# A change to a kernel

A Trainium2 kernel in Tile. Each change is traced through the code before it is run; then its result is given, and at the end why.

## The inputs

From the reference program:

~~~python
D_MODEL = 2048
BATCH = 1
SEQ = 256
DEPTH = 1
HEAD_DIM = 128
MIX_WIDTH = D_MODEL
GDN_WIDTH = MIX_WIDTH // 2
MOBA_WIDTH = MIX_WIDTH - GDN_WIDTH
GDN_HEADS = GDN_WIDTH // HEAD_DIM
MOBA_HEADS = MOBA_WIDTH // HEAD_DIM
CONV_WIDTH = 4
GDN_CHUNK = 64
MOBA_BLOCK = 256
MOBA_TOPK = 3
MOBA_QCHUNK = 16
MEM_LEN = 256
MEM_HEADS = 4
MEM_WIDTH = MEM_HEADS * HEAD_DIM
D_FF = 4 * D_MODEL
NORM_EPS = 1e-6
IN_SPLITS = (GDN_WIDTH, GDN_WIDTH, GDN_WIDTH, GDN_WIDTH, GDN_HEADS, GDN_HEADS,
             MOBA_WIDTH, MOBA_WIDTH, MOBA_WIDTH)
IN_WIDTH = sum(IN_SPLITS)
kernel_name = 'hybrid_gdn_moba_block'
F32 = jnp.float32
_drawn_inputs = setup_inputs
def setup_inputs(seed: int = 0) -> dict:
    key = jax.random.key(seed)
    ks = jax.random.split(key, 24)
    nrm = lambda kk, shape, fan_in: jax.random.normal(kk, shape, F32) * fan_in ** -0.5
    gain = lambda kk, n: 1.0 + 0.02 * jax.random.normal(kk, (DEPTH, n), F32)
    dt = jnp.exp(jax.random.uniform(ks[5], (DEPTH, GDN_HEADS), F32, np.log(1e-3), np.log(1e-1)))
    return {
        'x': jax.random.normal(ks[0], (BATCH, SEQ, D_MODEL), F32),
        'mem': jax.random.normal(ks[1], (BATCH, MEM_LEN, D_MODEL), F32),
        'pre_mix_norm': gain(ks[2], D_MODEL),
        'w_in': nrm(ks[3], (DEPTH, D_MODEL, IN_WIDTH), D_MODEL),
        'conv_w': nrm(ks[4], (DEPTH, CONV_WIDTH, 3 * GDN_WIDTH), CONV_WIDTH),
        'a_log': jnp.log(jax.random.uniform(ks[6], (DEPTH, GDN_HEADS), F32, 1.0, 16.0)),
        'dt_bias': dt + jnp.log(-jnp.expm1(-dt)),
        'gdn_norm_w': gain(ks[7], HEAD_DIM),
        'w_out': nrm(ks[8], (DEPTH, MIX_WIDTH, D_MODEL), MIX_WIDTH),
        'post_mix_norm': gain(ks[9], D_MODEL),
        'pre_mem_norm': gain(ks[10], D_MODEL),
        'mem_kv_norm': gain(ks[11], D_MODEL),
        'w_mq': nrm(ks[12], (DEPTH, D_MODEL, MEM_WIDTH), D_MODEL),
        'w_mk': nrm(ks[13], (DEPTH, D_MODEL, MEM_WIDTH), D_MODEL),
        'w_mv': nrm(ks[14], (DEPTH, D_MODEL, MEM_WIDTH), D_MODEL),
        'w_mo': nrm(ks[15], (DEPTH, MEM_WIDTH, D_MODEL), MEM_WIDTH),
        'post_mem_norm': gain(ks[16], D_MODEL),
        'pre_mlp_norm': gain(ks[17], D_MODEL),
        'w_up': nrm(ks[18], (DEPTH, D_MODEL, D_FF), D_MODEL),
        'w_down': nrm(ks[19], (DEPTH, D_FF, D_MODEL), D_FF),
        'post_mlp_norm': gain(ks[20], D_MODEL),
    }
def setup_inputs(seed=0):
    import zlib
    import numpy as np
    out = dict(_drawn_inputs(seed))
    spreads = {}
    factors = {'gdn_norm_w': 4.431,
     'post_mix_norm': 3.825,
     'pre_mem_norm': 4.91,
     'mem_kv_norm': 3.389,
     'post_mem_norm': 45.393,
     'pre_mlp_norm': 51.857,
     'post_mlp_norm': 86.044}
    for name, (base, spread) in spreads.items():
        noise = np.random.default_rng([zlib.crc32(name.encode()), seed]).standard_normal(out[name].shape)
        drawn = base * np.exp(spread * noise) if base else spread * noise
        out[name] = __import__('jax').numpy.asarray(drawn.astype(out[name].dtype))
    for name, factor in factors.items():
        out[name] = (out[name] * factor).astype(out[name].dtype)
    return out
~~~

## The kernel

This version passes the check below.

~~~python
from contextlib import ExitStack
import concourse.bass as bass
import concourse.tile as tile
from concourse import mybir
from concourse._compat import with_exitstack
F32 = mybir.dt.float32
F32R = mybir.dt.float32r
I32 = mybir.dt.int32
AF = mybir.ActivationFunctionType
OP = mybir.AluOpType
AX = mybir.AxisListType
PSUM = bass.MemoryType.PSUM
DRAM = bass.MemoryType.DRAM
P = 128
T = 256
D = 2048
KT = 16
H = 8
HM = 4
EPS = 1e-6
QS = 128.0 ** -0.5
NEG = -1e30
RSQ = float(0x5F3759DF)
GH = 4 * (32 * T + 32)
NRAW, NHI, NLO, AHEAD = 3, 4, 4, 3
@with_exitstack
def layer(ctx, tc, xT, xn, memT, memn, cols, wab, win, wout, wmq, wmk, wmv, wmo, wup, wdn, wpost, out):
    nc = tc.nc
    V, S, G, TE = nc.vector, nc.scalar, nc.gpsimd, nc.tensor
    cp = ctx.enter_context(tc.tile_pool(name="cp", bufs=1))
    wp = ctx.enter_context(tc.tile_pool(name="wp", bufs=1))
    ap_ = ctx.enter_context(tc.tile_pool(name="act", bufs=1))
    sm = ctx.enter_context(tc.tile_pool(name="sm", bufs=1))
    ps = ctx.enter_context(tc.tile_pool(name="ps", bufs=1, space=PSUM))
    dr = ctx.enter_context(tc.tile_pool(name="dr", bufs=1, space=DRAM))
    def mm(o, l, r, start=True, stop=True, skip=False):
        TE.matmul(o, l, r, start=start, stop=stop, skip_group_check=skip)
    class Stream:
        def __init__(s, plan):
            s.units, s.done, s.pos, s.raw = [], [], 0, {}
            for n, (src, a, fine) in enumerate(plan):
                step = 1 if fine else a // 2
                s.units += [(n, src, a, k, step, fine) for k in range(0, a, step)]
        def emit(s):
            n, src, a, k, step, fine = s.units[len(s.done)]
            v = src.rearrange("p (a c) -> p a c", a=a)
            c = v.shape[2]
            if k == 0:
                s.raw[n] = wp.tile([P, a, c], F32, tag="wraw", name="wraw", bufs=NRAW)
                if not fine:
                    nc.sync.dma_start(s.raw[n], v)
            r = s.raw[n][:, k:k + step]
            if fine:
                nc.sync.dma_start(r, v[:, k:k + step])
            hi = wp.tile([P, step, c], F32R, tag="whi", name="whi", bufs=NHI)
            S.activation(hi, r, AF.Copy)
            lo = wp.tile([P, step, c], F32R, tag="wlo", name="wlo", bufs=NLO)
            V.tensor_tensor(lo, r, hi.bitcast(F32), OP.subtract)
            s.done.append([(hi[:, i], lo[:, i]) for i in range(step)])
        def next(s):
            while len(s.done) < min(s.pos + 1 + AHEAD, len(s.units)):
                s.emit()
            s.pos += 1
            u = s.done[s.pos - 1]
            s.done[s.pos - 1] = None
            return u
    bg = []
    def tick():
        for g in list(bg):
            if next(g, bg) is bg:
                bg.remove(g)
    def drain():
        while bg:
            tick()
    def mmps():
        return ps.tile([P, 512], F32, tag="mm", name="mm", bufs=4)
    def aux():
        return ps.tile([P, 512], F32, tag="ax", name="ax", bufs=3)
    def three(o, whi, wlo, act, k, first, last):
        mm(o, whi, act[0][k], start=first, stop=False)
        mm(o, whi, act[1][k], start=False, stop=False)
        mm(o, wlo, act[0][k], start=False, stop=last)
    def a_tile(act):
        o = mmps()[:, :T]
        k = 0
        while k < KT:
            for w in ws.next():
                three(o, *w, act, k, k == 0, k == KT - 1)
                k += 1
            tick()
        return o
    def a_group(act, order, pre=None):
        o = [mmps()[:, :T] for _ in range(4)]
        n = 0
        while n < KT:
            if pre:
                pre(n)
            for w in ws.next():
                for c in range(4):
                    cs = slice(c * P, (c + 1) * P)
                    three(o[c], w[0][:, cs], w[1][:, cs], act, order[n], n == 0, n == KT - 1)
                n += 1
            tick()
        return o
    def b_group(act, kts, last=False):
        o = [mmps() for _ in range(2)]
        def run(t, units, k):
            s = slice(t * P, (t + 1) * P)
            for w in units:
                kt = kts[k]
                f, l = k == 0, k == len(kts) - 1
                mm(o[t], act[0][kt][:, s], w[0], start=f, stop=False)
                mm(o[t], act[0][kt][:, s], w[1], start=False, stop=False)
                mm(o[t], act[1][kt][:, s], w[0], start=False, stop=l)
                k += 1
        k = 0
        while k < len(kts):
            w = ws.next()
            if last and k + 2 * len(w) == len(kts):
                w = w + ws.next()
            for t in range(2):
                run(t, w, k)
            k += len(w)
            tick()
        return o
    def rsqrt(y, a, tmp, half):
        V.tensor_scalar(y.bitcast(I32), a.bitcast(I32), -0.5, RSQ, OP.mult, OP.add)
        V.tensor_scalar(half, a, -0.5, None, OP.mult)
        for _ in range(3):
            V.tensor_tensor(tmp, y, y, OP.mult)
            V.tensor_tensor(tmp, tmp, half, OP.mult)
            V.scalar_tensor_tensor(y, tmp, 1.5, y, OP.add, OP.mult)
    def small(w, name):
        return sm.tile([P, w], F32, name=name, tag=name)
    def rstd_cols(ssq, name):
        r, a = small(2, name), small(2, "rsa")
        V.tensor_scalar(a, ssq, 1.0 / D, EPS, OP.mult, OP.add)
        rsqrt(r, a, small(2, "rst"), small(2, "rsh"))
        return r
    def row_bcast(r, name):
        dg = sm.tile([P, 2, P], F32, tag="diag", name="dg")
        pb = aux()
        for t in range(2):
            V.tensor_scalar(dg[:, t], ident, r[:, t:t + 1], None, OP.mult)
        for t in range(2):
            mm(pb[:, t * P:(t + 1) * P], ones, dg[:, t])
        b = sm.tile([P, T], F32, tag=name, name=name)
        S.activation(b, pb[:, :T], AF.Copy)
        return b
    def col_sum(sq, name):
        pc = aux()
        for t in range(2):
            mm(pc[:, t:t + 1], sq[:, t * P:(t + 1) * P], ones[:, 0:1])
        return rstd_cols(pc[:, 0:2], name)
    ctx.enter_context(tc.manual_schedule(engines={mybir.EngineType.PE}))
    ident = cp.tile([P, P], F32, name="ident")
    dist = cp.tile([P, 384], F32, name="dist")
    cmask = cp.tile([P, T], F32, name="cmask")
    ones = cp.tile([P, P], F32, name="ones")
    lm = cp.tile([P, 2, P], F32, name="lm")
    cl = cp.tile([P, 6 * KT + 96 + 3], F32, name="cl")
    S.dma_start(cl, cols)
    n_pre, n_post, n_pmem, n_kv, n_pomem, n_pmlp = [cl[:, i * KT:(i + 1) * KT] for i in range(6)]
    cw = cl[:, 96:192]
    gw = cl[:, 192:193]
    alog, dtb = cl[0:H, 193:194], cl[0:H, 194:195]
    def norm_split(act, xs, wcol, k):
        S.activation(act[0][k], xs, AF.Copy, scale=wcol[:, k:k + 1])
        V.scalar_tensor_tensor(act[1][k], xs, wcol[:, k:k + 1], act[0][k].bitcast(F32), OP.mult, OP.subtract)
    def xslot(name):
        hl = [ap_.tile([P, KT, T], F32R, tag="x" + i, name=name + i) for i in "hl"]
        return [[a[:, k] for k in range(KT)] for a in hl]
    plan = [(win[i], 4, i == 0) for i in range(4)]
    plan += [(win[i], KT, False) for i in range(4, 24)]
    plan += [(win[i], 4, False) for i in range(24, 32)]
    plan += [(win[i], KT, False) for i in range(32, 56)]
    plan += [(wout[i], 4, False) for i in range(16)]
    plan += [(wmk[i], KT, False) for i in range(HM)]
    plan += [(wmq[i], KT, False) for i in range(HM)]
    plan += [(wmv[i], 4, False) for i in range(4)]
    plan += [(wmo[i], 4, False) for i in range(4)]
    for half in range(2):
        plan += [(wup[32 * half + i], 4 if half == 0 and i < 4 else KT, False) for i in range(32)]
        plan += [(wdn[32 * half + i], 4, False) for i in range(32)]
    ws = Stream(plan)
    def prep(act, src, wcol, pool, q):
        xs = pool.tile([P, 4, T], F32, tag="xs", name="xs", bufs=2)
        nc.sync.dma_start(xs, src[q])
        for k in range(4):
            norm_split(act, xs[:, k], wcol, 4 * q + k)
    def stat_load(src, pool, name):
        ssq = small(2, name + "s")
        for t in range(2):
            xr = pool.tile([P, D], F32, tag="xr", name="xr", bufs=1)
            nc.sync.dma_start(xr, src[t])
            S.activation(xr, xr, AF.Square, accum_out=ssq[:, t:t + 1])
        return ssq
    hx = xslot("x0")
    with tc.tile_pool(name="ld", bufs=1) as ld:
        ii = ld.tile([P, 384], I32, name="ii")
        fi = ld.tile([P, 384], F32, name="fi")
        G.iota(ii[:, 0:128], pattern=[[1, 128]], base=0, channel_multiplier=-1)
        G.iota(ii[:, 128:384], pattern=[[1, 256]], base=-128, channel_multiplier=-1)
        xs0 = ld.tile([P, 4, T], F32, tag="xs", name="xs0", bufs=2)
        for k in range(4):
            S.dma_start(xs0[:, k], xT[0, :, k])
        def first(n):
            if n == 0:
                for k in range(4):
                    norm_split(hx, xs0[:, k], n_pre, k)
            if n % 4 == 0 and n < 12:
                prep(hx, xT, n_pre, ld, n // 4 + 1)
            if n == 12:
                V.tensor_copy(fi, ii)
                V.tensor_scalar(ident, fi[:, 0:128], 0.0, None, OP.is_equal)
                V.memset(ones, 1.0)
        o_first = a_group(hx, list(range(KT)), first)
        r0 = rstd_cols(stat_load(xn, ld, "x0"), "x0r")
        r0b = row_bcast(r0, "x0b")
        V.tensor_scalar(dist, fi, 0.0, NEG, OP.is_gt, OP.mult)
        V.scalar_tensor_tensor(dist, fi, 0.0, dist, OP.min, OP.add)
        V.memset(cmask[:, P:], 0.0)
        V.tensor_scalar(cmask[:, :P], fi[:, 0:128], 0.0, NEG, OP.is_lt, OP.mult)
        V.memset(lm, 0.0)
        V.memset(lm[32:64, 0, 0:32], 1.0)
        V.memset(lm[96:128, 0, 64:96], 1.0)
        V.memset(lm[64:128, 1, 0:64], 1.0)
    with tc.tile_pool(name="p1", bufs=1) as p1:
        def t1(shape=None, name="t1"):
            return p1.tile(shape or [P, T], F32, tag="t1", name=name, bufs=14)
        def t3(shape, name="t3"):
            return p1.tile(shape, F32, tag="t3", name=name, bufs=7)
        xcs = [p1.tile([P, 3 + T], F32, name=f"xc{i}", tag=f"xc{i}") for i in range(3)]
        for c in xcs:
            V.memset(c[:, 0:3], 0.0)
        count = [0]
        def conv_silu2(o, ch, dst):
            c = xcs[count[0] % 3]
            count[0] += 1
            V.tensor_tensor(c[:, 3:], o, r0b, OP.mult)
            y, th = t1(), t1()
            S.activation(y, c[:, 3:3 + T], AF.Copy, scale=cw[:, 4 * ch + 3:4 * ch + 4])
            for i in (2, 1, 0):
                V.scalar_tensor_tensor(y, c[:, i:i + T], cw[:, 4 * ch + i:4 * ch + i + 1], y, OP.mult, OP.add)
            S.activation(th, y, AF.Tanh, scale=0.5)
            V.scalar_tensor_tensor(dst, th, 1.0, y, OP.add, OP.mult)
        gscr = dr.tile([1, (H + 1) * GH], F32, name="gscr")
        GA = [p1.tile([P, 2, 384], F32, name=f"ga{h}", tag=f"ga{h}") for h in range(H)]
        ssk, ssqq, sso = small(16, "ssk"), small(16, "ssqq"), small(16, "sso")
        gcc, bec = small(16, "gcc"), small(16, "bec")
        rk, brk, bvk, cc = [small(16, n) for n in ("rk", "brk", "bvk", "cc")]
        gwh = small(1, "gwh")
        gd = dr.tile([1, H * T], F32, name="gd")
        rd = dr.tile([16, P], F32, name="rd")
        ab = p1.tile([40, T], F32, name="ab")
        kqs, vo = {}, {}
        def square_sums(x, dst, h):
            sq = t1()
            S.activation(sq, x, AF.Square)
            yield
            pc = aux()
            for b in range(2):
                mm(pc[:, b:b + 1], sq[:, b * P:(b + 1) * P], ones[:, 0:1])
            V.tensor_copy(dst[:, h::H], pc[:, 0:2])
        def ab_tile():
            raw = wp.tile([P, KT, 40], F32, tag="wraw", name="abraw", bufs=NRAW)
            nc.sync.dma_start(raw, wab.rearrange("p (k c) -> p k c", k=KT))
            hi = wp.tile([P, KT, 40], F32R, tag="whi", name="abh", bufs=NHI)
            S.activation(hi, raw, AF.Copy)
            lo = wp.tile([P, KT, 40], F32R, tag="wlo", name="abl", bufs=NLO)
            V.tensor_tensor(lo, raw, hi.bitcast(F32), OP.subtract)
            o = aux()[0:40, :T]
            for k in range(KT):
                three(o, hi[:, k], lo[:, k], hx, k, k == 0, k == KT - 1)
            return o
        def decays(o):
            V.memset(ab, 0.0)
            z, bb, e = t1([H, T]), t1([40, T]), t1([H, T])
            V.tensor_tensor(z, o[0:H], r0b[0:H], OP.mult)
            V.tensor_scalar(z, z, dtb, None, OP.add)
            V.tensor_tensor(bb[32:40], o[32:40], r0b[32:40], OP.mult)
            S.activation(bb[32:40], bb[32:40], AF.Tanh, scale=0.5)
            V.tensor_scalar(ab[32:40], bb[32:40], 0.5, 0.5, OP.mult, OP.add)
            V.tensor_scalar(e, z, -1.0, None, OP.mult)
            V.tensor_tensor(e, e, z, OP.min)
            ea = small(1, "ea")[0:H]
            S.activation(ea, alog, AF.Exp)
            S.activation(e, e, AF.Exp)
            S.activation(e, e, AF.Ln, bias=1.0)
            V.scalar_tensor_tensor(z, z, 0.0, e, OP.max, OP.add)
            V.tensor_scalar(z, z, ea, -1.0, OP.mult, OP.mult)
            for b in range(2):
                s = slice(b * P, (b + 1) * P)
                V.tensor_tensor_scan(ab[0:H, s], ones[0:H, 0:P], z[:, s], 0.0, OP.mult, OP.add)
            last = small(1, "gl")[0:H]
            V.tensor_copy(last, ab[0:H, P - 1:P])
            V.tensor_scalar(ab[0:H, 0:P], ab[0:H, 0:P], last, None, OP.subtract)
            G.dma_start(gd.rearrange("o (h t) -> (o h) t", h=H), ab[0:H])
            V.tensor_scalar(gwh, gw, 0.5, None, OP.mult)
            yield
            yield
            yield
            pt = aux()
            for b in range(2):
                TE.transpose(pt[:, b * 40:(b + 1) * 40], ab[:, b * P:(b + 1) * P], ident[0:40, 0:40])
            ptv = pt[:, 0:80].rearrange("p (b c) -> p b c", b=2)
            V.tensor_copy(gcc.rearrange("p (b h) -> p b h", b=2), ptv[:, :, 0:H])
            V.tensor_copy(bec.rearrange("p (b h) -> p b h", b=2), ptv[:, :, 32:40])
        def gram(h):
            kq = kqs[h]
            qs = square_sums(kq[:, 1], ssqq, h)
            next(qs)
            gr = t1()
            G.dma_start(gr, bass.AP(tensor=gd.tensor, offset=gd.offset + h * T, ap=[[0, P], [1, T]]))
            yield
            e = t3([P, 384])
            V.scalar_tensor_tensor(e[:, 0:T], gr, gcc[:, h:h + 1], cmask, OP.subtract, OP.min)
            V.scalar_tensor_tensor(e[:, T:], gr[:, P:], gcc[:, H + h:H + h + 1], cmask[:, 0:P], OP.subtract, OP.min)
            S.activation(e, e, AF.Exp)
            yield
            next(qs, None)
            g0, g1 = aux(), aux()
            mm(g0, kq[:, 0, 0:P], kq.rearrange("p a t -> p (a t)"))
            mm(g1[:, 0:T].rearrange("p (a t) -> p a t", a=2), kq[:, 0, P:T], kq[:, :, P:T])
            ga = GA[h]
            V.tensor_tensor(ga[:, :, 0:T], g0.rearrange("p (a t) -> p a t", a=2),
                            e[:, None, 0:T].to_broadcast([P, 2, T]), OP.mult)
            V.tensor_tensor(ga[:, :, T:], g1[:, 0:T].rearrange("p (a t) -> p a t", a=2),
                            e[:, None, T:].to_broadcast([P, 2, P]), OP.mult)
            for b in range(2):
                jk = t1([P, P])
                V.scalar_tensor_tensor(jk, ga[:, 0, 256 * b:256 * b + P], 1.0, ident, OP.mult, OP.mult,
                                       accum_out=ssk[:, b * H + h:b * H + h + 1])
            for b in range(2):
                G.dma_start(bass.AP(tensor=gscr.tensor, offset=gscr.offset + h * GH + b * P, ap=[[T, P], [1, P]]),
                            ga[:, 0, 256 * b:256 * b + P])
        tr = ap_.tile([P, 2, 16, P], F32, tag="yg", name="tr")
        G.memset(tr, 0.0)
        ntb = ap_.tile([64, 2, 32, 32], F32, tag="ym", name="ntb")
        pbm = p1.tile([P, 2, 1024], F32, tag="mv", name="pbk")
        def inverse():
            ssa = small(16, "ssa")
            V.tensor_scalar(ssa, ssk, 4 * EPS, None, OP.add)
            rsqrt(rk, ssa, small(16, "sst"), small(16, "ssh"))
            V.tensor_tensor(brk, bec, rk, OP.mult)
            V.scalar_tensor_tensor(cc, brk, -1.0, rk, OP.mult, OP.mult)
            V.tensor_scalar(bvk, brk, 0.5, None, OP.mult)
            yield
            ptc = aux()
            TE.transpose(ptc[0:16, 0:P], cc, ident)
            ccr = t1([16, P])
            V.tensor_copy(ccr, ptc[0:16, 0:P])
            ccd = dr.tile([16, P], F32, name="ccd")
            G.dma_start(ccd, ccr)
            nbk, tbk = ntb[:, 0], ntb[:, 1]
            pbk = pbm[0:64].rearrange("p a b -> p (a b)")[:, 0:1024].rearrange("p (a b) -> p a b", a=32)
            cbk = small(32, "cbk")[0:64]
            G.dma_start(cbk, bass.AP(tensor=ccd.tensor, offset=ccd.offset, ap=[[32, 64], [1, 32]]))
            for b in range(2):
                G.dma_start(nbk[32 * b:32 * b + 32],
                            bass.AP(tensor=gscr.tensor, offset=gscr.offset + b * P,
                                    ap=[[32 * T + 32, 32], [T, 32], [1, 32]]))
            V.memset(tbk, 0.0)
            V.memset(tbk.rearrange("p a b -> p (a b)")[:, 0::33], 1.0)
            yield
            yield
            V.tensor_tensor(nbk, nbk, cbk[:, None, :].to_broadcast([64, 32, 32]), OP.mult)
            for i in range(31):
                n, w = 31 - i, i + 1
                pr = pbk[:, 0:n, 0:w]
                V.tensor_tensor(pr, nbk[:, i, i + 1:32].unsqueeze(2).to_broadcast([64, n, w]),
                                tbk[:, i:i + 1, 0:w].to_broadcast([64, n, w]), OP.mult)
                V.tensor_tensor(tbk[:, i + 1:32, 0:w], tbk[:, i + 1:32, 0:w], pr, OP.add)
                if i % 3 == 2:
                    yield
            V.tensor_copy(pbk, tbk.rearrange("p a b -> p b a"))
            for x, src in enumerate((tbk, pbk)):
                sc = dr.tile([64, 1024], F32, name=f"sc{x}")
                G.dma_start(sc, src.rearrange("p a b -> p (a b)"))
                for g in range(4):
                    G.dma_start(tr[32 * g:32 * g + 32, x, :, 32 * g:32 * g + 32],
                                bass.AP(tensor=sc.tensor, offset=sc.offset + 1024 * g,
                                        ap=[[32, 32], [4096, 16], [1, 32]]))
            for _ in range(6):
                yield
            bg.extend(level(j) for j in range(0, 16, 4))
            for _ in range(5):
                yield
            for h in range(H):
                bg.append(delta_out(h))
                yield
                yield
                yield
        def level(j0):
            four = lambda p: p.rearrange("p (a b) -> p a b", a=4)
            for _ in range(j0 // 4):
                yield
            for l in range(2):
                py = aux()
                y = t3([P, 4, P])
                for j in range(4):
                    b, h = divmod(j0 + j, H)
                    mm(py[:, j * P:(j + 1) * P], GA[h][:, 0, 256 * b:256 * b + P], tr[:, 0, j0 + j])
                for j in range(4):
                    V.scalar_tensor_tensor(y[:, j], py[:, j * P:(j + 1) * P], cc[:, j0 + j:j0 + j + 1], lm[:, l],
                                           OP.mult, OP.mult)
                yield
                pr = aux()
                for j in range(4):
                    mm(pr[:, j * P:(j + 1) * P], y[:, j], tr[:, 1, j0 + j])
                if l == 0:
                    pt = aux()
                    for j in range(4):
                        mm(pt[:, j * P:(j + 1) * P], tr[:, 1, j0 + j], y[:, j])
                    V.tensor_tensor(tr[:, 0, j0:j0 + 4], tr[:, 0, j0:j0 + 4], four(pt), OP.add)
                V.tensor_tensor(tr[:, 1, j0:j0 + 4], tr[:, 1, j0:j0 + 4], four(pr), OP.add)
                yield
        def delta_out(h):
            vT = vo[h]
            pv = aux()
            vp = [t1([P, P]), t1([P, P])]
            for b in range(2):
                TE.transpose(pv[:, b * P:(b + 1) * P], vT[:, b * P:(b + 1) * P], ident)
            for b in range(2):
                S.activation(vp[b], pv[:, b * P:(b + 1) * P], AF.Copy, scale=bvk[:, b * H + h:b * H + h + 1])
            yield
            u = [t1([P, P]), t1([P, P])]
            pu = aux()
            mm(pu[:, 0:P], tr[:, 1, h], vp[0])
            S.activation(u[0], pu[:, 0:P], AF.Copy)
            yield
            px = aux()
            mm(px[:, 0:P], GA[h][:, 0, P:T], u[0])
            V.scalar_tensor_tensor(vp[1], px[:, 0:P], cc[:, H + h:H + h + 1], vp[1], OP.mult, OP.add)
            yield
            pu = aux()
            mm(pu[:, 0:P], tr[:, 1, H + h], vp[1])
            S.activation(u[1], pu[:, 0:P], AF.Copy)
            yield
            po = aux()
            mm(po[:, 0:P], u[0], GA[h][:, 1, 0:P])
            mm(po[:, P:T], u[0], GA[h][:, 1, P:T], stop=False)
            mm(po[:, P:T], u[1], GA[h][:, 1, T:], start=False)
            qs = square_sums(po[:, 0:T], sso, h)
            next(qs)
            ow = p1.tile([P, T], F32, tag="vo", name="ow", bufs=H)
            S.activation(ow, po[:, 0:T], AF.Copy, scale=gwh)
            vo[h] = ow
            yield
            next(qs, None)
            if h == H - 1:
                bg.append(gate_rows())
        def gate_rows():
            a, r = small(16, "ssa"), small(16, "ror")
            V.tensor_scalar(ssqq, ssqq, 4 * EPS, P * EPS, OP.add, OP.mult)
            V.scalar_tensor_tensor(a, sso, 1.0 / P, ssqq, OP.mult, OP.add)
            rsqrt(r, a, small(16, "sst"), small(16, "ssh"))
            yield
            ptc = aux()
            TE.transpose(ptc[0:16, 0:P], r, ident)
            rr = t1([16, P])
            V.tensor_copy(rr, ptc[0:16, 0:P])
            G.dma_start(rd, rr)
            for h in range(H):
                g = t1()
                G.dma_start(g.rearrange("p (b t) -> p b t", b=2),
                            bass.AP(tensor=rd.tensor, offset=rd.offset + h * P, ap=[[0, P], [H * P, 2], [1, P]]))
                V.tensor_tensor(vo[h], vo[h], g, OP.mult)
                if h % 2:
                    yield
        for j in range(2):
            kqs[j] = t3([P, 2, T])
            conv_silu2(o_first[2 * j], 8 + j, kqs[j][:, 0])
            conv_silu2(o_first[2 * j + 1], j, kqs[j][:, 1])
        bg.append(decays(ab_tile()))
        for h in range(2, H):
            kqs[h] = t3([P, 2, T])
            conv_silu2(a_tile(hx), 8 + h, kqs[h][:, 0])
            conv_silu2(a_tile(hx), h, kqs[h][:, 1])
            if h == 2:
                bg.append(gram(0))
                tick()
                bg.append(gram(1))
            bg.append(gram(h))
        for h in range(H):
            o = a_tile(hx)
            vo[h] = p1.tile([P, T], F32, tag="vo", name="vT", bufs=H)
            conv_silu2(o, 16 + h, vo[h])
            if h == 1:
                bg.append(inverse())
        mv = p1.tile([P, 2, 1024], F32, tag="mv", name="mv")
        for c in range(2):
            o = b_group(hx, list(range(KT)))
            for t in range(2):
                S.activation(mv[:, t, 512 * c:512 * (c + 1)], o[t], AF.Copy, scale=r0[:, t:t + 1])
        ym = ap_.tile([P, 2, H, T], F32R, tag="ym", name="ym")
        def moba(h, q, k):
            pS = aux()
            mm(pS[:, 0:P], q[:, 0:P], k[:, 0:P])
            mm(pS[:, P:384], q[:, P:T], k)
            s = t3([P, 384])
            V.scalar_tensor_tensor(s, dist, 2.0 ** -(h + 1), pS[:, 0:384], OP.mult, OP.add)
            mx, su, rs = [sm.tile([P, 2], F32, tag=i, name=i, bufs=2) for i in ("mx", "su", "rs")]
            blk = (slice(0, P), slice(P, 384))
            for t in range(2):
                V.tensor_reduce(mx[:, t:t + 1], s[:, blk[t]], AX.X, OP.max, negate=True)
            for t in range(2):
                S.activation(s[:, blk[t]], s[:, blk[t]], AF.Exp, bias=mx[:, t:t + 1], accum_out=su[:, t:t + 1])
            V.reciprocal(rs, su)
            for t in range(2):
                V.tensor_scalar(s[:, blk[t]], s[:, blk[t]], rs[:, t:t + 1], None, OP.mult)
            yield
            yield
            pP = aux()
            for c in (0, P, T):
                TE.transpose(pP[:, c:c + P], s[:, c:c + P], ident)
            pt = t3([P, 384])
            S.activation(pt, pP[:, 0:384], AF.Copy)
            yield
            po = aux()
            hs = slice(h * P, (h + 1) * P)
            mm(po[:, 0:P], mv[:, 0, hs], pt[:, 0:P])
            mm(po[:, P:T], mv[:, 0, hs], pt[:, P:T], stop=False)
            mm(po[:, P:T], mv[:, 1, hs], pt[:, T:384], start=False)
            S.activation(ym[:, 0, h], po[:, 0:T], AF.Copy)
            V.tensor_tensor(ym[:, 1, h], po[:, 0:T], ym[:, 0, h].bitcast(F32), OP.subtract)
        for h in range(H):
            o = a_tile(hx)
            q, k = t1(), t1()
            V.scalar_tensor_tensor(q, o, QS, r0b, OP.mult, OP.mult)
            o = a_tile(hx)
            V.tensor_tensor(k, o, r0b, OP.mult)
            bg.append(moba(h, q, k))
        yg = None
        zs = []
        def gated(h, z):
            V.tensor_tensor(z, vo[h], z, OP.mult)
            S.activation(yg[:, 0, h], z, AF.Copy)
            V.tensor_tensor(yg[:, 1, h], z, yg[:, 0, h].bitcast(F32), OP.subtract)
        for h in range(H):
            o = a_tile(hx)
            z, th = t1(), t1()
            V.tensor_tensor(z, o, r0b, OP.mult)
            S.activation(th, z, AF.Tanh, scale=0.5)
            V.scalar_tensor_tensor(z, th, 1.0, z, OP.add, OP.mult)
            if yg is None and not bg:
                yg = ap_.tile([P, 2, H, T], F32R, tag="yg", name="yg")
            zs.append((h, z))
            if yg is not None:
                for a in zs:
                    gated(*a)
                zs = []
        assert not bg and not zs
    xp = ctx.enter_context(tc.tile_pool(name="xp", bufs=1))
    x1 = xp.tile([P, KT, T], F32, tag="x1", name="x1")
    with ExitStack() as es:
        p2 = es.enter_context(tc.tile_pool(name="p2", bufs=1))
        for q in range(4):
            nc.sync.dma_start(x1[:, 4 * q:4 * q + 4], xT[q])
        ssr = small(8, "ssr")
        def stat_out(o, c, dst, copy):
            for t in range(2):
                jk = p2.tile([P, 512], F32, tag="jk", name="jk")
                S.activation(jk, o[t], AF.Square, accum_out=ssr[:, 4 * t + c:4 * t + c + 1])
                if c < 3:
                    copy(dst[:, t, 512 * c:512 * (c + 1)], o[t])
        def residual(src, last, wcol, ncol, act, name):
            ssq = small(2, "ssq")
            V.tensor_reduce(ssq, ssr.rearrange("p (t c) -> p t c", t=2), AX.X, OP.add)
            r = rstd_cols(ssq, name)
            acc = p2.tile([P, 2, T], F32, tag="acc", name="acc")
            for n, c in enumerate((3, 0, 1, 2)):
                m = [p2.tile([P, 512], F32, tag="mr", name="mr", bufs=5) for _ in range(2)]
                for t in range(2):
                    S.activation(m[t], last[t] if c == 3 else src[:, t, 512 * c:512 * (c + 1)], AF.Copy,
                                 scale=r[:, t:t + 1])
                for i in range(2):
                    yield
                    pT = aux()
                    for j in range(2):
                        for t in range(2):
                            TE.transpose(pT[:, j * T + t * P:j * T + (t + 1) * P],
                                         m[t][:, (2 * i + j) * P:(2 * i + j + 1) * P], ident)
                    for j in range(2):
                        k = 4 * c + 2 * i + j
                        V.scalar_tensor_tensor(x1[:, k], pT[:, j * T:(j + 1) * T], wcol[:, k:k + 1], x1[:, k],
                                               OP.mult, OP.add)
                        norm_split(act, x1[:, k], ncol, k)
                    k = 4 * c + 2 * i
                    if n + i == 0:
                        S.activation(acc, x1[:, k:k + 2], AF.Square)
                    else:
                        sq = p2.tile([P, 2, T], F32, tag="mr", name="sq", bufs=5)
                        S.activation(sq, x1[:, k:k + 2], AF.Square)
                        V.tensor_tensor(acc, acc, sq, OP.add)
            V.tensor_tensor(acc[:, 0], acc[:, 0], acc[:, 1], OP.add)
            yield
            yield
            rows.append(col_sum(acc[:, 0], name + "n"))
            yield
            rows[-1] = row_bcast(rows[-1], name + "nb")
        rows = []
        y = [[yg[:, i, k] for k in range(H)] + [ym[:, i, k] for k in range(H)] for i in range(2)]
        order = list(range(8, 16)) + list(range(8))
        mix = p2.tile([P, 2, D], F32, tag="mix", name="mix")
        hm = xslot("m0")
        ssm = []
        with tc.tile_pool(name="ld2", bufs=1) as ld2:
            def mem_in():
                for q in range(4):
                    prep(hm, memT, n_kv, ld2, q)
                    for _ in range(4):
                        yield
                ssm.append(rstd_cols(stat_load(memn, ld2, "mm"), "mmr"))
                yield
                yield
                ssm.append(row_bcast(ssm[0], "mmb"))
            bg.append(mem_in())
            for c in range(4):
                om = b_group(y, order)
                stat_out(om, c, mix, lambda d, s: S.activation(d, s, AF.Copy))
            assert not bg
        rm, rmb = ssm
        p2c = es.enter_context(tc.tile_pool(name="p2c", bufs=1))
        km = p2c.tile([P, HM, T], F32, name="km")
        yb = [ap_.tile([P, 2, H, T], F32R, tag=t, name="h1" + t) for t in ("yg", "ym")]
        h1 = [[a[:, i, k] for i in range(2) for k in range(H)] for a in yb]
        bg.append(residual(mix, om, n_post, n_pmem, h1, "x1"))
        next(bg[0])
        for h in range(HM):
            V.tensor_tensor(km[:, h], a_tile(hm), rmb, OP.mult)
        qm = p2c.tile([P, HM, T], F32, name="qm")
        vm = p2c.tile([P, 2, 512], F32, name="vm")
        chl = p2c.tile([P, 2, HM, T], F32R, name="chl")
        pts = {}
        def cross(h):
            pS = aux()
            for t in range(2):
                mm(pS[:, t * T:(t + 1) * T], qm[:, h, t * P:(t + 1) * P], km[:, h])
            s = p2.tile([P, 2, T], F32, tag="mr", name="cs", bufs=5)
            mx, su, rs = [sm.tile([P, 2], F32, tag=i, name=i, bufs=2) for i in ("mx", "su", "rs")]
            V.tensor_reduce(mx, pS.rearrange("p (a b) -> p a b", a=2), AX.X, OP.max, negate=True)
            for t in range(2):
                S.activation(s[:, t], pS[:, t * T:(t + 1) * T], AF.Exp, bias=mx[:, t:t + 1], accum_out=su[:, t:t + 1])
            V.reciprocal(rs, su)
            for t in range(2):
                V.tensor_scalar(s[:, t], s[:, t], rs[:, t:t + 1], None, OP.mult)
            yield
            yield
            pP = aux()
            for m in range(2):
                for t in range(2):
                    TE.transpose(pP[:, m * T + t * P:m * T + (t + 1) * P], s[:, t, m * P:(m + 1) * P], ident)
            pts[h] = p2c.tile([P, 2, T], F32, tag="cpt", name="cpt", bufs=HM)
            S.activation(pts[h], pP.rearrange("p (a b) -> p a b", a=2), AF.Copy)
        om = [a_tile(h1) for _ in range(2)]
        assert not bg
        for h in range(HM):
            if h > 1:
                om.append(a_tile(h1))
            V.scalar_tensor_tensor(qm[:, h], om[h], QS, rows[0], OP.mult, OP.mult)
            if h:
                bg.append(cross(h - 1))
        bg.append(cross(HM - 1))
        o = b_group(hm, list(range(KT)))
        for t in range(2):
            S.activation(vm[:, t], o[t], AF.Copy, scale=rm[:, t:t + 1])
        assert not bg
        for h in range(HM):
            po = aux()
            for m in range(2):
                mm(po[:, 0:T], vm[:, m, h * P:(h + 1) * P], pts[h][:, m], start=m == 0, stop=m == 1)
            S.activation(chl[:, 0, h], po[:, 0:T], AF.Copy)
            V.tensor_tensor(chl[:, 1, h], po[:, 0:T], chl[:, 0, h].bitcast(F32), OP.subtract)
        ch = [[chl[:, i, k] for k in range(HM)] for i in range(2)]
        ca = p2.tile([P, 2, D], F32, tag="mix", name="ca")
        for c in range(4):
            om = b_group(ch, list(range(HM)))
            stat_out(om, c, ca, V.tensor_copy)
        h2 = xslot("h2")
        res = residual(ca, om, n_pomem, n_pmlp, h2, "x2")
        next(res)
        next(res)
        x2n = None
        def step(n):
            if n % 2 == 0:
                next(res, None)
        o_first = a_group(h2, list(range(12, 16)) + list(range(12)), step)
        for _ in res:
            pass
    p3 = ctx.enter_context(tc.tile_pool(name="p3", bufs=1))
    x2n = p3.tile([P, 2, D], F32, name="x2n")
    ssf = small(8, "ssf")
    r2b = rows[1]
    def natural():
        for t in range(2):
            for c in range(4):
                px = aux()
                for i in range(4):
                    TE.transpose(px[:, i * P:(i + 1) * P], x1[:, 4 * c + i, t * P:(t + 1) * P], ident)
                S.activation(x2n[:, t, 512 * c:512 * (c + 1)], px, AF.Copy)
                yield
    for half in range(2):
        pc = [ap_.tile([P, 2, 8, T], F32R, tag=t, name="f" + t) for t in ("yg", "ym")]
        pc += [p3.tile([P, 2, 8, T], F32R, tag="fp", name="fp", bufs=2) for _ in range(2)]
        f = [[pc[k // 8][:, i, k % 8] for k in range(32)] for i in range(2)]
        def up_out(o, j):
            t = p3.tile([P, T], F32, tag="ft", name="ft", bufs=3)
            V.tensor_tensor(t, o, r2b, OP.mult)
            V.scalar_tensor_tensor(t, t, 0.0, t, OP.max, OP.mult)
            S.activation(f[0][j], t, AF.Copy)
            V.tensor_tensor(f[1][j], t, f[0][j].bitcast(F32), OP.subtract)
        j = 0
        if half == 0:
            for o in o_first:
                up_out(o, j)
                j += 1
            bg.append(natural())
        while j < 32:
            up_out(a_tile(h2), j)
            j += 1
        if half == 0:
            fd = xp.tile([P, 2, D], F32, tag="x1", name="fd")
        else:
            wrow = ap_.tile([P, D], F32, tag="xl", name="wrow")
            nc.sync.dma_start(wrow, bass.AP(tensor=wpost.tensor, offset=wpost.offset, ap=[[0, P], [1, D]]))
        for c in range(4):
            o = b_group(f, list(range(32)), last=half == 1 and c == 3)
            cs = slice(512 * c, 512 * (c + 1))
            for t in range(2):
                if half == 0:
                    S.activation(fd[:, t, cs], o[t], AF.Copy)
                else:
                    V.tensor_tensor(fd[:, t, cs], fd[:, t, cs], o[t], OP.add)
                    jk = p3.tile([P, 512], F32, tag="fj", name="fj")
                    S.activation(jk, fd[:, t, cs], AF.Square, accum_out=ssf[:, 4 * t + c:4 * t + c + 1])
                    V.tensor_tensor(fd[:, t, cs], fd[:, t, cs], wrow[:, cs], OP.mult)
    for t in range(2):
        ssq, a, r = small(1, f"fs{t}"), small(1, f"fa{t}"), small(1, f"fr{t}")
        V.tensor_reduce(ssq, ssf[:, 4 * t:4 * t + 4], AX.X, OP.add)
        V.tensor_scalar(a, ssq, 1.0 / D, EPS, OP.mult, OP.add)
        rsqrt(r, a, small(1, f"ft{t}"), small(1, f"fh{t}"))
        for c in range(4):
            cs = slice(512 * c, 512 * (c + 1))
            V.scalar_tensor_tensor(x2n[:, t, cs], fd[:, t, cs], r, x2n[:, t, cs], OP.mult, OP.add)
            nc.sync.dma_start(out[t, :, cs], x2n[:, t, cs])
def prepare(inputs):
    import numpy as np
    g = {k: np.ascontiguousarray(v) for k, v in inputs.items()}
    c = np.ascontiguousarray
    def a_cols(w):
        n = w.shape[1] // P
        return w.reshape(KT, P, n, P).transpose(2, 1, 0, 3).reshape(n, P, D)
    def b_cols(w):
        kq, cg = w.shape[0] // 512, w.shape[1] // 512
        return w.reshape(kq, 4, P, cg, 512).transpose(3, 0, 2, 1, 4).reshape(cg, kq, P, D)
    def seq(x):
        return c(x.reshape(T, 4, 4, P).transpose(1, 3, 2, 0)), c(x.reshape(2, P, D))
    def col(v):
        return v.reshape(-1, P).T
    wi = g["w_in"][0]
    gq, gk, gv, gz = [a_cols(wi[:, i * 1024:(i + 1) * 1024]) for i in range(4)]
    o = 4112
    mq, mk = [a_cols(wi[:, o + i * 1024:o + (i + 1) * 1024]) for i in range(2)]
    mv = b_cols(wi[:, o + 2048:])
    first = b_cols(np.concatenate([wi[:, 1024 * (1 - i) + h * P:1024 * (1 - i) + (h + 1) * P]
                                   for h in range(2) for i in range(2)], axis=1))
    pairs = np.stack([gk[2:], gq[2:]], 1).reshape(12, P, D)
    mqk = np.stack([mq, mk], 1).reshape(16, P, D)
    win = np.concatenate([first.reshape(4, P, D), pairs, gv, mv.reshape(8, P, D), mqk, gz])
    z24 = np.zeros((D, 24), wi.dtype)
    wab = np.concatenate([wi[:, 4096:4104], z24, wi[:, 4104:4112]], axis=1)
    wab = wab.reshape(KT, P, 40).transpose(1, 0, 2).reshape(P, KT * 40)
    rows = np.zeros((P, 2), wi.dtype)
    rows[:H, 0] = g["a_log"][0]
    rows[:H, 1] = g["dt_bias"][0]
    cols = np.concatenate(
        [col(g[n][0]) for n in ("pre_mix_norm", "post_mix_norm", "pre_mem_norm", "mem_kv_norm", "post_mem_norm",
                                "pre_mlp_norm")]
        + [g["conv_w"][0].reshape(4, 24, P).transpose(2, 1, 0).reshape(P, 96), g["gdn_norm_w"][0][:, None], rows],
        axis=1)
    order = list(range(8, 16)) + list(range(8))
    wo = b_cols(g["w_out"][0].reshape(KT, P, D)[order].reshape(D, D)).reshape(16, P, D)
    up = g["w_up"][0]
    first = b_cols(up[:, :512]).reshape(4, P, D)[[3, 0, 1, 2]]
    wup = np.concatenate([first, a_cols(up)[4:]])
    wd = g["w_down"][0]
    wdn = np.concatenate([b_cols(wd[i * 4096:(i + 1) * 4096]).reshape(32, P, D) for i in range(2)])
    xT, xn = seq(g["x"][0])
    memT, memn = seq(g["mem"][0])
    arrays = dict(xT=xT, xn=xn, memT=memT, memn=memn, cols=cols, wab=wab, win=win, wout=wo,
                  wmq=a_cols(g["w_mq"][0]), wmk=a_cols(g["w_mk"][0]), wmv=b_cols(g["w_mv"][0])[0],
                  wmo=b_cols(g["w_mo"][0])[:, 0], wup=wup, wdn=wdn, wpost=g["post_mlp_norm"])
    return {k: c(v) for k, v in arrays.items()}
def kernel(**inputs):
    import numpy as np
    import concourse.bacc as bacc
    from concourse.bass_utils import run_bass_kernel_spmd
    nc = bacc.Bacc("TRN2", target_bir_lowering=False, num_devices=1)
    arrays, args = {}, []
    for name, a in prepare(inputs).items():
        arrays[f"in_{name}_dram"] = a
        args.append(nc.dram_tensor(f"in_{name}_dram", a.shape, mybir.dt.from_np(a.dtype), kind="ExternalInput").ap())
    args.append(nc.dram_tensor("out_0_dram", (2, P, D), F32, kind="ExternalOutput").ap())
    with tile.TileContext(nc) as tc:
        layer(tc, *args)
    r = run_bass_kernel_spmd(nc, [arrays], core_ids=[0])
    return np.asarray(r.results[0]["out_0_dram"]).reshape(1, T, D)
~~~

## The check

Each version is built for the chip and then run in the instruction-level simulator with its race detector on. The run must end, and the outputs must be finite and agree with the reference within bounds. A version can fail by a data race, a semaphore race, a deadlock, NaN or inf, wrong values, a read of memory that it has not written, or a refusal by the build. The simulator fills memory that was never written with NaN and refuses most reads of bytes that still belong to an earlier tile. Tile gives a tile its slot at its first write; tiles of one tag take their slots in the order in which the code first writes them, while other ready work may be reordered; a deadlock over slots is found when the kernel is built. The race detector takes semaphore waits and drains, with what follows from them, as order. Queue order serves between TensorE's matmuls and transposes, except in the row-tile case below; on another engine it does not order a compute instruction's write after an earlier compute instruction's read, whatever the distance. It also counts as data races, when nothing orders them, two engines on one PSUM bank and 32-partition quadrant, reads included; two matmuls from different row tiles of one tiling mode into one bank and quadrant; and two Pool instructions in which different Q7 cores both read or both write the same 16 partitions, the cores being counted from each operand's start partition. A wait on an engine's compute instruction covers its earlier compute instructions. Most reads of SBUF or PSUM bytes last written under another tensor's name are refused, padding included.

## Change 1, to the kernel above

~~~diff
--- before.py
+++ after.py
@@ -73,7 +73,7 @@
         while bg:
             tick()
     def mmps():
-        return ps.tile([P, 512], F32, tag="mm", name="mm", bufs=4)
+        return ps.tile([P, 512], F32, tag="mm", name="mm", bufs=5)
     def aux():
         return ps.tile([P, 512], F32, tag="ax", name="ax", bufs=3)
     def three(o, whi, wlo, act, k, first, last):
@@ -93,9 +93,10 @@
         o = [mmps()[:, :T] for _ in range(4)]
         n = 0
         while n < KT:
+            u = ws.next()
             if pre:
                 pre(n)
-            for w in ws.next():
+            for w in u:
                 for c in range(4):
                     cs = slice(c * P, (c + 1) * P)
                     three(o[c], w[0][:, cs], w[1][:, cs], act, order[n], n == 0, n == KT - 1)
@@ -171,9 +172,9 @@
         hl = [ap_.tile([P, KT, T], F32R, tag="x" + i, name=name + i) for i in "hl"]
         return [[a[:, k] for k in range(KT)] for a in hl]
     plan = [(win[i], 4, i == 0) for i in range(4)]
-    plan += [(win[i], KT, False) for i in range(4, 24)]
+    plan += [(win[i], KT, False) for i in range(4, 16)]
     plan += [(win[i], 4, False) for i in range(24, 32)]
-    plan += [(win[i], KT, False) for i in range(32, 56)]
+    plan += [(win[i], KT, False) for i in list(range(16, 24)) + list(range(32, 56))]
     plan += [(wout[i], 4, False) for i in range(16)]
     plan += [(wmk[i], KT, False) for i in range(HM)]
     plan += [(wmq[i], KT, False) for i in range(HM)]
@@ -188,10 +189,10 @@
         nc.sync.dma_start(xs, src[q])
         for k in range(4):
             norm_split(act, xs[:, k], wcol, 4 * q + k)
-    def stat_load(src, pool, name):
+    def stat_load(src, pool, name, bufs=2):
         ssq = small(2, name + "s")
         for t in range(2):
-            xr = pool.tile([P, D], F32, tag="xr", name="xr", bufs=1)
+            xr = pool.tile([P, D], F32, tag="xr", name="xr", bufs=bufs)
             nc.sync.dma_start(xr, src[t])
             S.activation(xr, xr, AF.Square, accum_out=ssq[:, t:t + 1])
         return ssq
@@ -202,20 +203,22 @@
         G.iota(ii[:, 0:128], pattern=[[1, 128]], base=0, channel_multiplier=-1)
         G.iota(ii[:, 128:384], pattern=[[1, 256]], base=-128, channel_multiplier=-1)
         xs0 = ld.tile([P, 4, T], F32, tag="xs", name="xs0", bufs=2)
+        nc.sync.dma_start(xs0[:, 0], xT[0, :, 0])
+        S.dma_start(xs0[:, 1:4], xT[0, :, 1:4])
         for k in range(4):
-            S.dma_start(xs0[:, k], xT[0, :, k])
+            norm_split(hx, xs0[:, k], n_pre, k)
+        ssq0 = []
         def first(n):
-            if n == 0:
-                for k in range(4):
-                    norm_split(hx, xs0[:, k], n_pre, k)
-            if n % 4 == 0 and n < 12:
-                prep(hx, xT, n_pre, ld, n // 4 + 1)
+            if n < 3:
+                prep(hx, xT, n_pre, ld, n + 1)
+            if n == 4:
+                ssq0.append(stat_load(xn, ld, "x0"))
             if n == 12:
                 V.tensor_copy(fi, ii)
                 V.tensor_scalar(ident, fi[:, 0:128], 0.0, None, OP.is_equal)
                 V.memset(ones, 1.0)
         o_first = a_group(hx, list(range(KT)), first)
-        r0 = rstd_cols(stat_load(xn, ld, "x0"), "x0r")
+        r0 = rstd_cols(ssq0[0], "x0r")
         r0b = row_bcast(r0, "x0b")
         V.tensor_scalar(dist, fi, 0.0, NEG, OP.is_gt, OP.mult)
         V.scalar_tensor_tensor(dist, fi, 0.0, dist, OP.min, OP.add)
@@ -336,8 +339,7 @@
                             ga[:, 0, 256 * b:256 * b + P])
         tr = ap_.tile([P, 2, 16, P], F32, tag="yg", name="tr")
         G.memset(tr, 0.0)
-        ntb = ap_.tile([64, 2, 32, 32], F32, tag="ym", name="ntb")
-        pbm = p1.tile([P, 2, 1024], F32, tag="mv", name="pbk")
+        ntb = ap_.tile([64, 3, 32, 32], F32, tag="ym", name="ntb")
         def inverse():
             ssa = small(16, "ssa")
             V.tensor_scalar(ssa, ssk, 4 * EPS, None, OP.add)
@@ -352,8 +354,7 @@
             V.tensor_copy(ccr, ptc[0:16, 0:P])
             ccd = dr.tile([16, P], F32, name="ccd")
             G.dma_start(ccd, ccr)
-            nbk, tbk = ntb[:, 0], ntb[:, 1]
-            pbk = pbm[0:64].rearrange("p a b -> p (a b)")[:, 0:1024].rearrange("p (a b) -> p a b", a=32)
+            nbk, tbk, pbk = ntb[:, 0], ntb[:, 1], ntb[:, 2]
             cbk = small(32, "cbk")[0:64]
             G.dma_start(cbk, bass.AP(tensor=ccd.tensor, offset=ccd.offset, ap=[[32, 64], [1, 32]]))
             for b in range(2):
@@ -371,7 +372,7 @@
                 V.tensor_tensor(pr, nbk[:, i, i + 1:32].unsqueeze(2).to_broadcast([64, n, w]),
                                 tbk[:, i:i + 1, 0:w].to_broadcast([64, n, w]), OP.mult)
                 V.tensor_tensor(tbk[:, i + 1:32, 0:w], tbk[:, i + 1:32, 0:w], pr, OP.add)
-                if i % 3 == 2:
+                if i % 2 == 1:
                     yield
             V.tensor_copy(pbk, tbk.rearrange("p a b -> p b a"))
             for x, src in enumerate((tbk, pbk)):
@@ -381,10 +382,10 @@
                     G.dma_start(tr[32 * g:32 * g + 32, x, :, 32 * g:32 * g + 32],
                                 bass.AP(tensor=sc.tensor, offset=sc.offset + 1024 * g,
                                         ap=[[32, 32], [4096, 16], [1, 32]]))
-            for _ in range(6):
+            for _ in range(8):
                 yield
             bg.extend(level(j) for j in range(0, 16, 4))
-            for _ in range(5):
+            for _ in range(8):
                 yield
             for h in range(H):
                 bg.append(delta_out(h))
@@ -482,17 +483,16 @@
                 tick()
                 bg.append(gram(1))
             bg.append(gram(h))
+        bg.append(inverse())
+        mv = p1.tile([P, 2, 1024], F32, tag="mv", name="mv")
+        for c in range(2):
+            o = b_group(hx, list(range(KT)))
+            for t in range(2):
+                S.activation(mv[:, t, 512 * c:512 * (c + 1)], o[t], AF.Copy, scale=r0[:, t:t + 1])
         for h in range(H):
             o = a_tile(hx)
             vo[h] = p1.tile([P, T], F32, tag="vo", name="vT", bufs=H)
             conv_silu2(o, 16 + h, vo[h])
-            if h == 1:
-                bg.append(inverse())
-        mv = p1.tile([P, 2, 1024], F32, tag="mv", name="mv")
-        for c in range(2):
-            o = b_group(hx, list(range(KT)))
-            for t in range(2):
-                S.activation(mv[:, t, 512 * c:512 * (c + 1)], o[t], AF.Copy, scale=r0[:, t:t + 1])
         ym = ap_.tile([P, 2, H, T], F32R, tag="ym", name="ym")
         def moba(h, q, k):
             pS = aux()
@@ -611,7 +611,7 @@
                     prep(hm, memT, n_kv, ld2, q)
                     for _ in range(4):
                         yield
-                ssm.append(rstd_cols(stat_load(memn, ld2, "mm"), "mmr"))
+                ssm.append(rstd_cols(stat_load(memn, ld2, "mm", 1), "mmr"))
                 yield
                 yield
                 ssm.append(row_bcast(ssm[0], "mmb"))
~~~

### Trace

1. The diff, in order.
 - `mmps`: PSUM tag `mm` goes from 4 to 5 slots.
 - `a_group`: `ws.next()` is called before `pre(n)`.
 - `plan`: the eight `mv` sources (24..31) go before the eight `gv` sources (16..23).
 - `stat_load`: tag `xr` has 2 slots by default.
 - First block: `xs0` is loaded by two DMAs, `norm_split` for k 0..3 moves ahead of `a_group`, `prep` runs at n = 0, 1, 2, and `stat_load` at n = 4.
 - `ntb` becomes `[64, 3, 32, 32]`; `pbm` under tag `mv` goes, and `pbk` is `ntb[:, 2]`.
 - `inverse`: yields after odd i; the waits of 6 and 5 become 8 and 8.
 - `inverse()` is appended straight after the key/query loop; the `mv` b_groups run before the value tiles.
 - `mem_in` passes `bufs=1`.

2. PSUM. Each tile is 512 fp32 = 2 KiB, one bank. Tag `mm` has 5 and tag `ax` 3, which makes 8 banks of 8. The pool fits exactly and no two live tiles share a bank.

3. Stream order. `prepare` builds `win` as first 0..3, pairs 4..15, gv 16..23, mv 24..31, mqk 32..47, gz 48..55. The new plan gives 0..3, 4..15, 24..31, 16..23, 32..55. Consumption is `a_group`, 12 a_tiles for h = 2..7, two b_groups of four a=4 sources each, 8 value a_tiles, 16 moba tiles, 8 gate tiles. Each consumer meets its own weights. The `whi` slots hold 8*128 or 2*512 fp32, 4 KiB either way.

4. Does calling `ws.next()` before `pre` overfill the four `whi` slots? The first call emits 4 units; the fifth is emitted at the second call, after unit 0's matmuls have been written down. The stream still runs three units ahead, and `pre` takes no `whi`. This closes.

5. Values of n in `a_group`. The fine source has 4 units of one, so n = 0, 1, 2, 3; then units of two: 4, 6, 8, 10, 12, 14. `n < 3` gives q = 1, 2, 3; n == 4 and n == 12 both occur. `hx[4]` is first read at n = 4, after q = 1 was split at n = 0. `hx[0]` to `hx[3]` are written before the group. The two DMAs of `xs0` cover columns 0 and 1:4, whole. Tag `xs` has two slots: q = 2 takes the slot of `xs0`, whose readers are ScalarE and VectorE instructions that depend on no later matmul. `ssq0[0]` exists before `rstd_cols`; `ident` and `ones` are set at n = 12, before `row_bcast`.

6. Space. `ld` grows by 8 KiB to 1.5 + 1.5 + 8 + 16 = 27 KiB, and closes before `p1`, which holds 14 KiB of t1, 14 KiB of t3, 24 KiB of GA and more. `ntb` is 12 KiB in tag `ym`, whose largest tile is 16 KiB. `ld2` keeps one `xr`. No total grows at its peak. `ntb[:, 2]` is 64 partitions of 32x32 and is written by the multiply `pr` before the add reads it, so the new `pbk` operands are sound.

7. Background schedule around the moved `inverse()`. The loop for h = 7 runs two a_tiles, then ends in `bg.append(gram(h))`. The next line is now `bg.append(inverse())`. No a_tile or b_group stands between them, so no `tick()` does. `gram(6)` was appended before the two tiles of h = 7, which give 4 ticks, and it needs 3, so it is gone. At the first tick of the first b_group `bg` is [gram(7), inverse].

8. Which step of `gram(7)` writes its statistic? Its first `next` runs `next(qs)`, the `gr` DMA, and yields. Its second computes `e` and yields. Its third does `next(qs, None)`, the two Gram matmuls, the `ga` products and `accum_out=ssk[:, b * H + h:b * H + h + 1]`, i.e. columns 7 and 15 of `ssk`, then the `gscr` DMAs.

9. What does `inverse` read at its first `next`? `V.tensor_scalar(ssa, ssk, 4 * EPS, None, OP.add)` takes all 16 columns. That is tick 1; columns 7 and 15 are written at tick 3. Could anything else write them? `ssk` is `small(16, "ssk")` with its own tag in `sm`; only `gram` writes it, and no memset does. `square_sums` in gram goes to `ssqq`. Could the dependency tracking put the later write first? It follows the code's order of accesses: the read comes first, the accumulator write later, so it keeps a write-after-read, not a read-after-write. In the earlier code the value tiles h = 0 and h = 1 gave 4 ticks before `inverse()` was appended, which covered gram's three steps; those ticks are what the move took away.

10. Second read of the same kind. At tick 2 `inverse` issues `G.dma_start(nbk[...], bass.AP(tensor=gscr.tensor, ...))` over all heads, since the [32*T+32, 32] dimension walks 8 heads with 4 diagonal blocks each. Head 7 of `gscr` is stored by gram(7) at tick 3. Those DRAM bytes are also unwritten when read. `cc` columns 7 and 15, derived from step 9, go to `ccd` at the same tick and on into `nbk`, `tr` and the output of head 7.

11. Remaining tick count, counted from the append: 16 for b_groups, 16 for values, 32 for moba, 16 for gates. `inverse` ends its 31-trip loop near tick 19, extends the levels near 27, starts `delta_out(0)` near 35 to 36 and `delta_out(7)` near 56; levels end near 35. `gate_rows` ends near 68, as does the last moba, so `yg` is taken within ticks 65 to 80 and the final assert holds. `ntb` is last read near tick 19, before `ym` is first written near 36 or later, so no slot cycle forms.

12. Weighing. The streams, banks, slots and space hold. The certain fault is the read of `ssk[:, 7]` and `ssk[:, 15]` at tick 1, before any instruction has written them, followed by head 7 of `gscr` at tick 2. It holds on every schedule because the program order itself is reversed. The bytes are never-written ones, which the simulator fills with NaN, so a NaN report on the way is the alternative label. The forecast is a read of unwritten memory.

Verdict before the run: it reads memory that it has not written, or goes out of bounds (chance of passing: 3 in 100).

### Result

The version read memory that it had not written, or went out of bounds.

~~~text
RuntimeError: Attempt to read data for sbuf tensor ssk_455 (id: 72) accessed memory that's partially uninitialized
~~~

## Trying a fix

Steps 8 and 9 found it: the tensor ssk_455 in the message is `ssk`, and its partially uninitialized bytes are columns 7 and 15, read at tick 1 and written by `gram(7)` at tick 3. Step 10's early `gscr` read is the same slip. Two yields open `inverse`.

~~~diff
--- before.py
+++ after.py
@@ -342,4 +342,6 @@
         ntb = ap_.tile([64, 3, 32, 32], F32, tag="ym", name="ntb")
         def inverse():
+            for _ in range(2):
+                yield
             ssa = small(16, "ssa")
             V.tensor_scalar(ssa, ssk, 4 * EPS, None, OP.add)
~~~

At tick 3 `gram(7)` stands before `inverse` in `bg`, so `ssk` is complete when read, and the `gscr` load moves to tick 4. Levels start at tick 30 and end at 37, `delta_out(0)` starts at 38 and `gate_rows` ends at 70. Then `yg` is taken at gate tile 2, with 12 `t1` tiles of 14 written from its first `z` on. The remaining risk is a fault hidden behind the first. Chance of passing: 87 in 100.

The patched version passed the check.

The pass confirms that both reads now follow their writes, and that nothing the first fault hid fails the check; it does not confirm the tick forecasts, and the patched version was not run on a chip. The patch cures the fault. It gives up two ticks of the lead that the change gave `inverse`, and its fixed count suits this queue only. The same two yields cover the `gscr` load; no other place needs mending.

## Why change 1 failed

The deciding rule is the check's ban on reading memory that the version has not written. Tile orders accesses as the code makes them, so a read traced before its producer gets no wait for it. Before the change, the value tiles for h = 0 and 1 gave four ticks ahead of the append, enough for gram's three steps. On a chip (not run), head 7's normalisation and inverse would use leftover bytes.

The trace in hindsight. The forecast was right. Steps 7 to 9 decided it. Recounting confirms, for the failing version, the four ticks for the two tiles of h = 7, the `inverse` loop ending at tick 19, levels added at 27, `delta_out(7)` appended at 56, and `gate_rows` ending at 68. Step 12 left the report open between NaN and an unwritten read; the message settles it as a refused read. The `gscr` read in step 10 is a real second fault that the failing run never reached, and the patched version does not have it.

To carry over. When a background generator is enqueued earlier, count the ticks between its append and its first read of shared data, and compare them with the steps the last producer still needs to write that data. The write and the read may fall in the same tick if the producer stands ahead of the reader in `bg`, as `gram(7)` does at tick 3 of the patched version.
